# A change to a kernel

A Trainium2 kernel in Tile. Each change is traced through the code before it is run; then its result is given, and at the end why.

## The inputs

From the reference program:

~~~python
D_MODEL = 2048
BATCH = 1
SEQ = 256
DEPTH = 1
MEM_LEN = 256
MIX_W = D_MODEL
LRU_W = MIX_W // 4
LRU_BLOCKS = 4
LRU_CONV = 4
LRU_C = 8.0
ML_W = 3 * MIX_W // 8
ML_HEADS = 4
ML_DH = ML_W // ML_HEADS
ML_QKV_BLOCK = 4
ML_CONV = 4
ML_CHUNK = 128
MO_W = MIX_W - LRU_W - ML_W
MO_HEADS = 6
MO_DH = MO_W // MO_HEADS
MOBA_BLOCK = 256
MOBA_TOPK = 3
MOBA_Q_CHUNK = 16
XA_HEADS = 4
XA_DH = 128
XA_W = XA_HEADS * XA_DH
RMS_EPS = 1e-6
LN_EPS = 1e-5
NEG_INF = -1e30
SPLIT_SIZES = (LRU_W, LRU_W, ML_W, ML_W, ML_W, ML_HEADS, ML_HEADS, MO_W, MO_W, MO_W, MO_W)
IN_COLS = sum(SPLIT_SIZES)
SPLIT_POINTS = tuple(int(v) for v in np.cumsum(SPLIT_SIZES)[:-1])
kernel_name = "hybrid_lru_mlstm_moba_block"
~~~

The reference program's inputs, by name, type and shape:

~~~text
x: float32 [1, 256, 2048]
mem: float32 [1, 256, 2048]
mix_norm_g: float32 [1, 2048]
w_in: float32 [1, 2048, 6408]
lru_conv_w: float32 [1, 4, 512]
lru_conv_b: float32 [1, 512]
lru_wa: float32 [1, 4, 128, 128]
lru_ba: float32 [1, 512]
lru_wx: float32 [1, 4, 128, 128]
lru_bx: float32 [1, 512]
lru_lambda: float32 [1, 512]
ml_conv_w: float32 [1, 4, 768]
ml_conv_b: float32 [1, 768]
ml_wq: float32 [1, 192, 4, 4]
ml_wk: float32 [1, 192, 4, 4]
ml_wv: float32 [1, 192, 4, 4]
ml_bi: float32 [1, 4]
ml_bf: float32 [1, 4]
ml_norm_g: float32 [1, 768]
w_out: float32 [1, 2048, 2048]
xa_norm_g: float32 [1, 2048]
mem_norm_g: float32 [1, 2048]
xa_wq: float32 [1, 2048, 512]
xa_wkv: float32 [1, 2048, 1024]
xa_wo: float32 [1, 512, 2048]
final_norm_g: float32 [2048]
~~~

## The kernel

This version passes the check below. Parts that the changes do not touch are left out, as marked.

~~~python
from collections import deque
from contextlib import ExitStack
import concourse.bass as bass
import concourse.tile as tile
from concourse import mybir
from concourse._compat import with_exitstack
from concourse.masks import make_identity
F32 = mybir.dt.float32
F32R = mybir.dt.float32r
AF = mybir.ActivationFunctionType
OP = mybir.AluOpType
AX = mybir.AxisListType
PSUM = bass.MemoryType.PSUM
T = 256
D = 2048
NK = D // 128
ML_DH = 192
RMS_EPS = 1e-6
LN_EPS = 1e-5
SLOPES = [0.25, 0.0625, 0.015625, 0.00390625, 0.5, 0.125]
DH_SCALE = 128 ** -0.5
ML_SCALE = ML_DH ** -0.5
O_LX, O_LZ, O_U, O_O, O_Z, O_IF, O_Q, O_K, O_V, O_MZ = (
    0, 512, 1024, 1792, 2560, 3328, 3336, 4104, 4872, 5640)
def _cols(*starts):
    return [(s, 128) for s in starts]
def _t(off, *tiles):
    return [off + 128 * i for i in tiles]
GROUPS = [
    ("lx", "w_in", "W", "x", _cols(*_t(O_LX, 0, 1, 2, 3))),
    ("u0", "w_in", "W", "x", _cols(*_t(O_U, 0, 1, 2, 3))),
    ("u1", "w_in", "W", "x", _cols(*_t(O_U, 4, 5), *_t(O_LZ, 0, 1))),
    ("o0", "w_in", "X", "x", [(O_O, 384), (O_IF, 8)]),
    ("o1", "w_in", "X", "x", [(O_O + 384, 384)]),
    ("q0", "w_in", "W", "x", _cols(*_t(O_LZ, 2, 3), *_t(O_Q, 0, 1))),
    ("q1", "w_in", "W", "x", _cols(*_t(O_Q, 2, 3, 4, 5))),
    ("k0", "w_in", "W", "x", _cols(*_t(O_K, 0, 1, 2, 3))),
    ("k1", "w_in", "W", "x", _cols(*_t(O_K, 4, 5), *_t(O_Z, 0, 1))),
    ("z0", "w_in", "W", "x", _cols(*_t(O_Z, 2, 3, 4, 5))),
    ("v0", "w_in", "X", "x", [(O_V, 384)]),
    ("v1", "w_in", "X", "x", [(O_V + 384, 384)]),
    ("z1", "w_in", "W", "x", _cols(*_t(O_MZ, 0, 1, 2, 3))),
    ("z2", "w_in", "W", "x", _cols(*_t(O_MZ, 4, 5))),
    ("out0", "w_out", "X", "y", [(0, 512)]),
    ("out1", "w_out", "X", "y", [(512, 512)]),
    ("out2", "w_out", "X", "y", [(1024, 512)]),
    ("out3", "w_out", "X", "y", [(1536, 512)]),
    ("ck", "xa_wkv", "W", "m", _cols(0, 128, 256, 384)),
    ("cq", "xa_wq", "W", "h", _cols(0, 128, 256, 384)),
    ("cv", "xa_wkv", "X", "m", [(512, 512)]),
    ("wo0", "xa_wo", "X", "c", [(0, 512)]),
    ("wo1", "xa_wo", "X", "c", [(512, 512)]),
# ... lines 53 to 55 left out
VEC = [("mix_g", 16), ("xa_g", 16), ("mem_g", 16), ("cw", 16), ("cb", 4), ("ba", 4), ("bx", 4),
       ("lam", 4), ("mcw", 24), ("mcb", 6), ("ng", 6), ("wq", 24), ("wk", 96), ("wv", 24), ("bif", 8)]
VO = {}
# ... lines 59 to 62 left out
NV = _n
def _chunks():
    out, off = [], 0
    for g, (name, mat, kind, act, cols) in enumerate(GROUPS):
        n = sum(c for _, c in cols)
        nk = 4 if mat == "xa_wo" else NK
        kc = 4 if n <= 256 else 2
# ... lines 70 to 73 left out
CHUNKS, WS_SIZE = _chunks()
@with_exitstack
def kernel_body(ctx: ExitStack, tc: tile.TileContext, xT, memT, x, mem, ws, vec_d, lw_d, fg_d, out):
    nc = tc.nc
    V, S, P, G = nc.vector, nc.scalar, nc.tensor, nc.gpsimd
    cst = ctx.enter_context(tc.tile_pool(name="cst", bufs=1))
    acts = ctx.enter_context(tc.tile_pool(name="acts", bufs=8))
    wraw = ctx.enter_context(tc.tile_pool(name="wraw", bufs=4))
    whl = ctx.enter_context(tc.tile_pool(name="whl", bufs=6))
    wk = ctx.enter_context(tc.tile_pool(name="wk", bufs=1))
    bdp = ctx.enter_context(tc.tile_pool(name="bdp", bufs=2))
    sm = ctx.enter_context(tc.tile_pool(name="sm", bufs=1))
    accp = ctx.enter_context(tc.tile_pool(name="accp", bufs=4, space=PSUM))
    psp = ctx.enter_context(tc.tile_pool(name="psp", bufs=4, space=PSUM))
    ctx.enter_context(tc.manual_schedule())
    RAW_BUFS, SPLIT_AHEAD, WARM = 4, 4, 4
    nps = [0]
    def ps():
        nps[0] += 1
        return psp.tile([128, 512], F32, tag="ps", name=f"ps{nps[0]}")
    def big(tag, *shape):
        n = 1
        for s in shape:
            n *= s
        t = wk.tile([128, 1556], F32, tag=f"w{tag}", name=f"w{tag}")
        v = t[:, :n]
        if len(shape) == 2:
            v = v.rearrange("p (a b) -> p a b", a=shape[0])
        elif len(shape) == 3:
            v = v.rearrange("p (a b c) -> p a b c", a=shape[0], b=shape[1])
        return v
    def small(name, *shape):
        t = sm.tile([128, *shape], F32, name=name, tag=name)
        return t
    def tt(out, a, b, op):
        V.tensor_tensor(out, a, b, op)
    def stt(out, a, s, b, op0, op1):
        V.scalar_tensor_tensor(out, a, s, b, op0=op0, op1=op1)
    raw, hi_w, lo_w = {}, {}, {}
    vec = cst.tile([128, NV], F32, name="vec")
    def vc(name, i, n=1):
        return vec[:, VO[name] + i:VO[name] + i + n]
    def load(i, part=(0, 1)):
        if i >= len(CHUNKS):
            return
        g, j, kc, n, off = CHUNKS[i]
        if i not in raw:
            raw[i] = wraw.tile([128, 1024], F32, tag="raw", name=f"raw{i}")
# ... lines 122 to 127 left out
        nc.sync.dma_start(r[:, :kc * n], bass.AP(tensor=ws.tensor, offset=ws.offset + off,
                                                 ap=[[kc * n, 128], [1, kc * n]]))
    def split(i, part=(0, 1)):
        if i >= len(CHUNKS):
            return
        g, j, kc, n, off = CHUNKS[i]
        r = raw[i]
        if i in hi_w:
            h, l = hi_w[i], lo_w[i]
        else:
            h = whl.tile([128, 1024], F32R, tag="wh", name=f"wh{i}")
            l = whl.tile([128, 1024], F32R, tag="wl", name=f"wl{i}")
        if i < 2:
            for kk in part:
                sl = slice(kk * n, (kk + 1) * n)
                S.activation(h[:, sl], r[:, sl], AF.Copy)
                tt(l[:, sl], r[:, sl], h[:, sl].bitcast(F32), OP.subtract)
        elif GROUPS[g][0] == "cq":
            for kk in range(2):
                sl = slice(kk * n, (kk + 1) * n)
                gk = vc("xa_g", 2 * j + kk)
                S.activation(h[:, sl], r[:, sl], AF.Copy, scale=gk)
                stt(l[:, sl], r[:, sl], gk, h[:, sl].bitcast(F32), OP.mult, OP.subtract)
        else:
            S.activation(h[:, :kc * n], r[:, :kc * n], AF.Copy)
            tt(l[:, :kc * n], r[:, :kc * n], h[:, :kc * n].bitcast(F32), OP.subtract)
        hi_w[i], lo_w[i] = h, l
    act_hi = {"x": [None] * 8, "y": [None] * 8, "m": [None] * 8, "h": [None] * 8, "c": [None] * 2}
    act_lo = {"x": [None] * 8, "y": [None] * 8, "m": [None] * 8, "h": [None] * 8, "c": [None] * 2}
    def act_pair(which, j):
        tag = "y" if which in "ym" else "x"
        h = acts.tile([128, 512], F32R, tag="h" + tag, name=f"ah_{which}{j}")
        l = acts.tile([128, 512], F32R, tag="l" + tag, name=f"al_{which}{j}")
        act_hi[which][j], act_lo[which][j] = h, l
        return h, l
    staged = {}
    def stage_load(which, src, j, part=(0, 2)):
        k0, k1 = part
        if j % 3 == 0 and k0 == 0:
            staged["big"] = big({"x": (5, 6, 7), "m": (5, 6, 9)}[which][j // 3], 3, 2, 256)
        t = staged["big"][:, j % 3]
        staged[which, j] = t
        nc.sync.dma_start(t[:, k0:k1], src[:, 2 * j + k0:2 * j + k1, :])
    def stage_split(which, gname, j, part=(0, 2)):
        t = staged[which, j]
        h, l = act_pair(which, j) if part[0] == 0 else (act_hi[which][j], act_lo[which][j])
        for kk in range(*part):
            sl = slice(kk * 256, kk * 256 + 256)
            gk = vc(gname, 2 * j + kk)
            if which == "x" and j < 2:
                V.tensor_scalar(h[:, sl], t[:, kk, :], gk, None, op0=OP.mult)
            else:
                S.activation(h[:, sl], t[:, kk, :], AF.Copy, scale=gk)
            stt(l[:, sl], t[:, kk, :], gk, h[:, sl].bitcast(F32), OP.mult, OP.subtract)
    def split_pair(which, j, src):
        h, l = act_pair(which, j)
        S.activation(h, src, AF.Copy)
        tt(l, src, h.bitcast(F32), OP.subtract)
    acc = {}
    def mm(i):
        g, j, kc, n, off = CHUNKS[i]
        name, mat, kind, act, cols = GROUPS[g]
        h, l = hi_w.pop(i), lo_w.pop(i)
        if j == 0:
            acc[g] = [accp.tile([128, 512], F32, tag="acc", name=f"acc_{name}{b}") for b in range(2)]
        a = acc[g]
        for kk in range(kc):
            k = kc * j + kk
            xh, xl = act_hi[act][k // 2], act_lo[act][k // 2]
            first, last, b = k == 0, k == NK - 1, k % 2 * 256
            if kind == "W":
                mv_h, mv_l = xh[:, b:b + 256], xl[:, b:b + 256]
                for m in range(n // 128):
                    o = a[m // 2][:, (m % 2) * 256:(m % 2) * 256 + 256]
                    sl = slice(kk * n + m * 128, kk * n + m * 128 + 128)
                    P.matmul(o, h[:, sl], mv_h, start=first and m % 2 == 0, stop=False, skip_group_check=True)
                    P.matmul(o, h[:, sl], mv_l, start=False, stop=False, skip_group_check=True)
                    if i:
                        P.matmul(o, l[:, sl], mv_h, start=False, stop=last, skip_group_check=True)
                for m in range(n // 128 if i == 0 else 0):
                    o = a[m // 2][:, (m % 2) * 256:(m % 2) * 256 + 256]
                    sl = slice(kk * n + m * 128, kk * n + m * 128 + 128)
                    P.matmul(o, l[:, sl], mv_h, start=False, stop=False, skip_group_check=True)
            else:
                mh, ml = h[:, kk * n:kk * n + n], l[:, kk * n:kk * n + n]
                for t in range(2):
                    if name == "cv" and j == 7:
                        continue
                    o = a[t][:, :n]
                    sl = slice(b + t * 128, b + t * 128 + 128)
                    P.matmul(o, xh[:, sl], mh, start=first, stop=False)
                    P.matmul(o, xh[:, sl], ml, start=False, stop=False)
                    P.matmul(o, xl[:, sl], mh, start=False, stop=last)
        if name == "cv" and j == 7:
            for t in range(2):
                for kk in range(2):
                    sl = slice(kk * 256 + t * 128, kk * 256 + t * 128 + 128)
                    P.matmul(a[t], xh[:, sl], h[:, kk * n:kk * n + n], start=False, stop=False)
                    P.matmul(a[t], xh[:, sl], l[:, kk * n:kk * n + n], start=False, stop=False)
                    P.matmul(a[t], xl[:, sl], h[:, kk * n:kk * n + n], start=False, stop=kk == 1)
    warm = small("warm", 2)
    V.memset(warm, 0.0)
    S.activation(warm, warm, AF.Copy)
    load(0, (0,))
    stage_load("x", xT, 0, (0, 1))
# ... lines 233 to 238 left out
    ones = cst.tile([128, 256], F32, name="ones")
    V.memset(ones, 1.0)
    p = ps()
    for _ in range(WARM):
        P.matmul(p[:, :256], ones[:, :128], ones, start=True, stop=True)
    ident = cst.tile([128, 128], F32, name="ident")
    make_identity(nc, ident)
    lw = big(9, 8, 128)
    def iota_dist(tile_ap, base):
        n = tile_ap.shape[-1]
        G.iota(tile_ap, pattern=[[-1, n]], base=base, channel_multiplier=1, allow_small_or_imprecise_dtypes=True)
        G.affine_select(tile_ap, tile_ap, pattern=[[-1, n]], compare_op=OP.is_ge, fill=1e32, base=base,
                        channel_multiplier=1)
    dmask = cst.tile([128, 32, 4], F32, name="dmask")
    bd = {}
    def expand(name, blk):
        t = bdp.tile([128, 6, 128], F32, name=f"bd_{name}", tag="bd")
        bd[name] = t
        for c in range(6):
            G.tensor_tensor(t[:, c, :].rearrange("p (b o) -> p b o", o=4), dmask,
                            blk(c)[:, None, :].to_broadcast([128, 32, 4]), OP.mult)
    def late_consts():
        G.memset(dmask, 1.0)
        G.affine_select(dmask, dmask, pattern=[[-4, 32], [0, 4]], compare_op=OP.is_ge, fill=0.0, base=0,
                        channel_multiplier=1)
        G.affine_select(dmask, dmask, pattern=[[4, 32], [0, 4]], compare_op=OP.is_ge, fill=0.0, base=3,
                        channel_multiplier=-1)
# ... lines 266 to 277 left out
    def rstd_of(out_t, ssq, n, eps):
        V.tensor_scalar(out_t, ssq, 1.0 / n, eps, op0=OP.mult, op1=OP.add)
        w = out_t.shape[-1]
        G.tensor_tensor(out_t, out_t, half[:, :w], OP.pow)
# ... lines 282 to 284 left out
        V.tensor_scalar(q, e, 2.0, None, op0=OP.add)
# ... lines 286 to 292 left out
        V.tensor_scalar(out_t, q, 2.0, None, op0=OP.mult)
# ... lines 294 to 298 left out
        S.activation(e, e, AF.Exp, scale=-1.0)
# ... lines 300 to 302 left out
        V.tensor_scalar(sp8, sp8, 8.0, None, op0=OP.mult)
# ... lines 304 to 306 left out
    sq = {}
    def square(which, j):
        t = staged[which, j]
        if j == 0:
# ... lines 311 to 316 left out
        if j == 7:
            G.tensor_tensor(sq[which][:, :256], sq[which][:, :256], sq[which][:, 256:], OP.add)
    def stats(which):
        p = ps()
        for t in range(2):
            P.matmul(p[:, t:t + 1], sq[which][:, t * 128:t * 128 + 128], ones[:, 0:1], start=True, stop=True)
        r = small(f"rstd_{which}", 2)
        rstd[which] = r
        rstd_of(r, p[:, 0:2], D, RMS_EPS)
        d = small("yt", 512)[:, :256].rearrange("p (a b) -> p a b", a=2)
        for t in range(2):
            V.tensor_scalar(d[:, t, :], ident, r[:, t:t + 1], None, op0=OP.mult)
        yield
        p = ps()
        P.matmul(p[:, :256], ones[:, :128], d.rearrange("p a b -> p (a b)"), start=True, stop=True)
        rr = small("rrow", 256)
        rrow[which] = rr
        S.activation(rr, p[:, :256], AF.Copy)
    def rb(which):
        return rrow[which][:, None, :].to_broadcast([128, 2, 256])
    def bank(a, b):
        return a[b].rearrange("p (a b) -> p a b", a=2)
    L = {}
    def lru_evac(a):
        xp = big(1, 4, 259)
        L["xp"] = xp
        V.memset(xp[:, :, 0:3], 0.0)
        for b in range(2):
            tt(xp[:, 2 * b:2 * b + 2, 3:259], bank(a, b), rb("x"), OP.mult)
        yield
    def lru_core():
        xp = L["xp"]
        xc = big(2, 4, 256)
        for c in range(4):
            S.activation(xc[:, c, :], xp[:, c, 0:256], AF.Identity, scale=vc("cw", 4 * c), bias=vc("cb", c))
            for j in range(1, 4):
                stt(xc[:, c, :], xp[:, c, j:j + 256], vc("cw", 4 * c + j), xc[:, c, :], OP.mult, OP.add)
            yield
        r, ig = big(3, 4, 256), big(4, 4, 256)
        for c in range(4):
            p = ps()
            P.matmul(p[:, :256], lw[:, c, :], xc[:, c, :], start=True, stop=True)
            P.matmul(p[:, 256:], lw[:, 4 + c, :], xc[:, c, :], start=True, stop=True)
            S.activation(r[:, c, :], p[:, :256], AF.Sigmoid, bias=vc("ba", c))
            S.activation(ig[:, c, :], p[:, 256:], AF.Sigmoid, bias=vc("bx", c))
            if c % 2:
                yield
        aa, th = big(5, 4, 256), big(6, 4, 256)
        for c in range(4):
            S.activation(aa[:, c, :], r[:, c, :], AF.Exp, scale=nsp8[:, c:c + 1])
            S.activation(th[:, c, :], r[:, c, :], AF.Tanh, scale=sp8[:, c:c + 1])
            if c % 2:
                yield
        tt(r, aa, aa, OP.mult)
        yield
        stt(th, r, 1.0, th, OP.add, OP.mult)
        yield
        S.activation(th, th, AF.Sqrt)
        tt(ig, ig, xc, OP.mult)
        yield
        tt(ig, th, ig, OP.mult)
        yield
        for c in range(4):
            V.tensor_tensor_scan(r[:, c, :], aa[:, c, :], ig[:, c, :], 0.0, op0=OP.mult, op1=OP.add)
        L["h"] = r
        yield
    def silu_evac(dst, a, b):
        tt(dst, bank(a, b), rb("x"), OP.mult)
        S.activation(dst, dst, AF.Silu)
    def lru_z(a, b, c):
        if c == 0:
            L["sz"] = big(1, 4, 256)
        silu_evac(L["sz"][:, c:c + 2, :], a, b)
        yield
    def lru_y():
        for j in range(2):
            yt = small("yt", 512)
            tt(yt, L["h"][:, 2 * j:2 * j + 2, :].rearrange("p a b -> p (a b)"),
               L["sz"][:, 2 * j:2 * j + 2, :].rearrange("p a b -> p (a b)"), OP.mult)
            split_pair("y", j, yt)
            yield
    M = {}
    def u_evac(a, b, c):
        if c == 0:
            M["u"] = big(7, 6, 259)
            V.memset(M["u"][:, :, 0:3], 0.0)
        tt(M["u"][:, c:c + 2, 3:259], bank(a, b), rb("x"), OP.mult)
        yield
    def ml_conv():
        u, uc = M["u"], big(8, 6, 256)
        M["uc"] = uc
        for c in range(6):
            S.activation(uc[:, c, :], u[:, c, 0:256], AF.Identity, scale=vc("mcw", 4 * c), bias=vc("mcb", c))
            for j in range(1, 4):
                stt(uc[:, c, :], u[:, c, j:j + 256], vc("mcw", 4 * c + j), uc[:, c, :], OP.mult, OP.add)
            yield
        for c in range(0, 6, 2):
            S.activation(uc[:, c:c + 2, :], uc[:, c:c + 2, :], AF.Silu)
        yield HARD
        yield HARD
    def o_evac(a, part):
        if part == 0:
            M["o"] = big(9, 2, 768)
            M["if"] = small("if", 2, 8)
            for t in range(2):
                stt(M["if"][:, t, :], a[t][:, 384:392], rstd["x"][:, t:t + 1], vc("bif", 0, 8), OP.mult, OP.add)
        for t in range(2):
            S.activation(M["o"][:, t, part * 384:part * 384 + 384], a[t][:, :384], AF.Sigmoid,
                         scale=rstd["x"][:, t:t + 1])
        yield
# ... lines 427 to 433 left out
        S.activation(e, e, AF.Exp, scale=-1.0)
# ... lines 435 to 439 left out
        for sl, n in ((slice(0, 256), 256), (slice(256, 384), 128)):
# ... lines 441 to 473 left out
    def ml_qkv():
        u, uc = M["u"], M["uc"]
        qT, v = big(2, 6, 256), big(4, 2, 4, 193)
        M["q"], M["v"] = qT, v
        V.memset(v[:, :, :, 192:193], 1.0)
        for c in range(0, 6, 2):
            p = ps()
            for cc in range(2):
                P.matmul(p[:, cc * 256:cc * 256 + 256], bd["qk"][:, c + cc, :], uc[:, c + cc, :], start=True, stop=True)
            S.activation(qT[:, c:c + 2, :], p.rearrange("p (a b) -> p a b", a=2), AF.Copy, scale=ML_SCALE)
            yield
        for t in range(2):
            for hp in range(2):
                p = ps()
                for c in range(3):
                    P.matmul(p[:, c * 128:c * 128 + 128], u[:, 3 * hp + c, 3 + t * 128:3 + t * 128 + 128],
                             bd["v"][:, 3 * hp + c, :], start=True, stop=True)
                S.activation(v[:, t, 2 * hp:2 * hp + 2, 0:192], p[:, :384].rearrange("p (a b) -> p a b", a=2), AF.Copy)
            yield
    FULL = [0, 2, 3, 5]
    HALF = [(1, 0), (1, 64), (4, 0), (4, 64)]
    def ml_heads():
        qT, kT, v = M["q"], M["uc"], M["v"]
# ... lines 497 to 500 left out
        def scores(h):
            pn = ps()
            P.matmul(pn[:, :256], M["sel"][:, h, :], ncm, start=True, stop=True)
            e = small(f"mo_l{h % 3}", 384)
            E[h] = e
            stt(e[:, :256], pn[:, :256], acol[:, 0, h:h + 1], cmask[:, :256], OP.add, OP.add)
            stt(e[:, 256:], pn[:, 128:256], acol[:, 1, h:h + 1], cmask[:, 256:], OP.add, OP.add)
            S.activation(e, e, AF.Exp)
            p = ps()
            f, (hf, b) = FULL[h], HALF[h]
            for sl, s0, j0 in ((slice(0, 256), 0, 0), (slice(256, 384), 128, 128)):
                P.matmul(p[:, sl], kT[:, f, s0:s0 + 128], qT[:, f, j0:256], start=True, stop=False)
                P.matmul(p[:, sl], kT[b:b + 64, hf, s0:s0 + 128], qT[b:b + 64, hf, j0:256], start=False, stop=True)
            tt(e, p[:, :384], e, OP.mult)
# ... lines 515 to 534 left out
        for n in range(6):
# ... lines 536 to 543 left out
            yield
    def ml_norm():
        hh = M["h"]
        mv, rs = small("ml_mv", 8, 2), small("ml_rs", 8)
        for t in range(2):
            for h in range(4):
                st = small("ml_st", 6)
                V.bn_stats(st, hh[:, t, h * 192:h * 192 + 192])
                V.bn_aggr(mv[:, 4 * t + h, :], st)
            yield
        V.tensor_scalar(rs, mv[:, :, 1], LN_EPS, None, op0=OP.add)
        G.tensor_tensor(rs, rs, half[:, :8], OP.pow)
        yield
        for t in range(2):
            for h in range(4):
                sl = slice(h * 192, h * 192 + 192)
                i = 4 * t + h
                V.tensor_scalar(hh[:, t, sl], hh[:, t, sl], mv[:, i, 0:1], rs[:, i:i + 1], op0=OP.subtract, op1=OP.mult)
            yield
        hT = big(8, 6, 256)
        M["hT"] = hT
        for c in range(0, 6, 2):
            p = ps()
            for cc in range(2):
                for t in range(2):
                    P.transpose(p[:, cc * 256 + t * 128:cc * 256 + t * 128 + 128],
                                hh[:, t, (c + cc) * 128:(c + cc) * 128 + 128], ident)
            for cc in range(2):
                S.activation(hT[:, c + cc, :], p[:, cc * 256:cc * 256 + 256], AF.Copy, scale=vc("ng", c + cc))
            yield
    def ml_z(a, b, c):
        if c == 0:
            M["sz"] = big(6, 6, 256)
        silu_evac(M["sz"][:, c:c + 2, :], a, b)
        yield
    def ml_y():
        src, sz = M["hT"], M["sz"]
        for j in range(3):
            yt = small("yt", 512)
            tt(yt, src[:, 2 * j:2 * j + 2, :].rearrange("p a b -> p (a b)"),
               sz[:, 2 * j:2 * j + 2, :].rearrange("p a b -> p (a b)"), OP.mult)
            split_pair("y", 2 + j, yt)
            yield
    B = {}
    def qk_evac(which, tag, a, b, c):
        if c == 0:
            B[which] = big(tag, 6, 256)
        tt(B[which][:, c:c + 2, :], bank(a, b), rb("x"), OP.mult)
        yield
    def v_evac(a, part):
        if part == 0:
            B["v"] = big(9, 2, 768)
        for t in range(2):
            S.activation(B["v"][:, t, part * 384:part * 384 + 384], a[t][:, :384], AF.Copy, scale=rstd["x"][:, t:t + 1])
        yield
    def mo_heads():
        q, k, v = B["q"], B["k"], B["v"]
        dist = small("mask", 512)[:, :384]
        iota_dist(dist[:, :128], 0)
        iota_dist(dist[:, 128:], 128)
        oT = big(1, 6, 256)
        B["o"] = oT
        Lg, PT = {}, {}
        def scores(h):
            p = ps()
            P.matmul(p[:, 0:128], q[:, h, 0:128], k[:, h, 0:128], start=True, stop=True)
            P.matmul(p[:, 128:384], q[:, h, 128:256], k[:, h, :], start=True, stop=True)
            l = small(f"mo_l{h % 3}", 384)
            Lg[h] = l
            stt(l, dist, -SLOPES[h] / DH_SCALE, p[:, :384], OP.mult, OP.add)
            mx, sm_ = small(f"mo_mx{h % 3}", 2), small(f"mo_sm{h % 3}", 2)
            V.reduce_max(mx[:, 0:1], l[:, 0:128], axis=AX.X)
            V.reduce_max(mx[:, 1:2], l[:, 128:384], axis=AX.X)
            V.tensor_scalar(mx, mx, -DH_SCALE, None, op0=OP.mult)
            for t, sl in ((0, slice(0, 128)), (1, slice(128, 384))):
                S.activation(l[:, sl], l[:, sl], AF.Exp, scale=DH_SCALE, bias=mx[:, t:t + 1], accum_out=sm_[:, t:t + 1])
            V.reciprocal(sm_, sm_)
            for t, sl in ((0, slice(0, 128)), (1, slice(128, 384))):
                V.tensor_scalar(l[:, sl], l[:, sl], sm_[:, t:t + 1], None, op0=OP.mult)
        def transposes(h):
            l = Lg[h]
            p = ps()
            for i in range(3):
                P.transpose(p[:, i * 128:i * 128 + 128], l[:, i * 128:i * 128 + 128], ident)
            pt = small(f"mo_p{h % 3}", 384)
            PT[h] = pt
            S.activation(pt, p[:, :384], AF.Copy)
        def values(h):
            pt = PT[h]
            p = ps()
            vs = slice(h * 128, h * 128 + 128)
            P.matmul(p[:, 0:256], v[:, 0, vs], pt[:, 0:256], start=True, stop=False, skip_group_check=True)
            P.matmul(p[:, 128:256], v[:, 1, vs], pt[:, 256:384], start=False, stop=True, skip_group_check=True)
            V.tensor_copy(oT[:, h, :], p[:, 0:256])
        for n in range(10):
            if n >= 4:
                values(n - 4)
            if 2 <= n <= 7:
                transposes(n - 2)
            if n < 6:
                scores(n)
            yield
    def mo_z(a, b, c):
        if c == 0:
            B["sz"] = big(2, 6, 256)
        silu_evac(B["sz"][:, c:c + 2, :], a, b)
        yield
    def mo_y(j0, j1):
        for j in range(j0, j1):
            yt = small("yt", 512)
            tt(yt, B["o"][:, 2 * j:2 * j + 2, :].rearrange("p a b -> p (a b)"),
               B["sz"][:, 2 * j:2 * j + 2, :].rearrange("p a b -> p (a b)"), OP.mult)
            split_pair("y", 5 + j, yt)
            yield
    X1 = {}
    XT_TAGS = (3, 4, 7, 8)
    ssq1 = small("ssq1", 2, 4)
    def x1_load(g):
        X1[g] = big(XT_TAGS[g], 2, 512)
        nc.sync.dma_start(X1[g], bass.AP(tensor=x.tensor, offset=x.offset + g * 512,
                                         ap=[[D, 128], [128 * D, 2], [1, 512]]))
        yield
    def x1_evac(a, g):
        t1 = X1[g]
        for t in range(2):
            tt(t1[:, t, :], a[t], t1[:, t, :], OP.add)
            junk = small("yt", 512)
            S.activation(junk, t1[:, t, :], AF.Square, accum_out=ssq1[:, t, g:g + 1])
        yield
        for j in range(2):
            p = ps()
            for kk in range(2):
                for t in range(2):
                    P.transpose(p[:, kk * 256 + t * 128:kk * 256 + t * 128 + 128],
                                t1[:, t, (2 * j + kk) * 128:(2 * j + kk) * 128 + 128], ident)
            split_pair("h", 2 * g + j, p)
            yield
    def x1_rstd():
        r = small("rstd_1", 2)
        rstd["1"] = r
        V.reduce_sum(r, ssq1, axis=AX.X)
        rstd_of(r, r, D, RMS_EPS)
        yield
    C = {}
    def ck_evac(a):
        C["k"] = big(1, 4, 256)
        for b in range(2):
            tt(C["k"][:, 2 * b:2 * b + 2, :], bank(a, b), rb("m"), OP.mult)
        yield
    def cq_evac(a):
        qT = big(2, 4, 256)
        for b in range(2):
            S.activation(qT[:, 2 * b:2 * b + 2, :], bank(a, b), AF.Copy)
        sc, nsc = small("ca_sc", 2), small("ca_nsc", 2)
        V.tensor_scalar(sc, rstd["1"], DH_SCALE, None, op0=OP.mult)
        V.tensor_scalar(nsc, rstd["1"], -DH_SCALE, None, op0=OP.mult)
        yield
        pr = [big(6, 4, 256), big(9, 4, 256)]
        for t in range(2):
            mx, sm_ = small(f"ca_mx{t}", 4), small(f"ca_sm{t}", 4)
            for hp in range(2):
                p = ps()
                for hh_ in range(2):
                    h = 2 * hp + hh_
                    P.matmul(p[:, hh_ * 256:hh_ * 256 + 256], qT[:, h, t * 128:t * 128 + 128], C["k"][:, h, :],
                             start=True, stop=True)
                V.reduce_max(mx[:, 2 * hp:2 * hp + 2], p.rearrange("p (a b) -> p a b", a=2), axis=AX.X)
                V.tensor_scalar(mx[:, 2 * hp:2 * hp + 2], mx[:, 2 * hp:2 * hp + 2], nsc[:, t:t + 1], None, op0=OP.mult)
                for hh_ in range(2):
                    h = 2 * hp + hh_
                    S.activation(pr[t][:, h, :], p[:, hh_ * 256:hh_ * 256 + 256], AF.Exp, scale=sc[:, t:t + 1],
                                 bias=mx[:, h:h + 1], accum_out=sm_[:, h:h + 1])
            V.reciprocal(sm_, sm_)
            for h in range(4):
                V.tensor_scalar(pr[t][:, h, :], pr[t][:, h, :], sm_[:, h:h + 1], None, op0=OP.mult)
            yield
        C["pT"] = [big(2, 4, 2, 128), big(5, 4, 2, 128)]
        for t in range(2):
            for hp in range(2):
                p = ps()
                for i in range(4):
                    h, m = 2 * hp + i // 2, i % 2
                    P.transpose(p[:, i * 128:i * 128 + 128], pr[t][:, h, m * 128:m * 128 + 128], ident)
                S.activation(C["pT"][t][:, 2 * hp:2 * hp + 2, :, :].rearrange("p a b c -> p (a b c)"), p, AF.Copy)
            yield
    def cv_out(a):
        v = [wk.tile([128, 512], F32, tag=f"w{i}", name=f"cv{i}") for i in (6, 1)]
        S.activation(v[0], a[0], AF.Copy, scale=rstd["m"][:, 0:1])
        V.tensor_scalar(v[1], a[1], rstd["m"][:, 1:2], None, op0=OP.mult)
        C["oh"], C["ol"] = [], []
        pv = [ps(), ps()]
        for t in range(2):
            for h in range(4):
                P.matmul(pv[t][:, h * 128:h * 128 + 128], v[0][:, h * 128:h * 128 + 128], C["pT"][t][:, h, 0, :],
                         start=h == 0, stop=False, skip_group_check=True)
        for t in range(2):
            p = pv[t]
            for h in range(4):
                P.matmul(p[:, h * 128:h * 128 + 128], v[1][:, h * 128:h * 128 + 128], C["pT"][t][:, h, 1, :],
                         start=False, stop=True, skip_group_check=True)
            oh, ol = act_pair("c", t)
            S.activation(oh, p, AF.Copy)
            tt(ol, p, oh.bitcast(F32), OP.subtract)
            C["oh"].append(oh)
            C["ol"].append(ol)
    ssq2 = small("ssq2", 2, 5)
    fgt = []
    XG = {}
    def fg_load(tags):
        for i, tag in enumerate(tags):
            t = big(tag, 1024)
            fgt.append(t)
            nc.sync.dma_start(t, bass.AP(tensor=fg_d.tensor, offset=fg_d.offset + i * 1024, ap=[[0, 128], [1, 1024]]))
    def wo_unit(first, g, t, parts=1):
        w = 512 // parts
        xg = acts.tile([128, 512], F32, tag="hy", name=f"xg{g}{t}")
        XG[g, t] = xg
        for c in range(parts):
            p = ps()[:, :w]
            for h in range(4):
                i = first + 2 * g + h // 2
                hw, lw_ = hi_w[i], lo_w[i]
                sl, n = slice(h * 128, h * 128 + 128), (h % 2) * 512 + c * w
                P.matmul(p, C["oh"][t][:, sl], hw[:, n:n + w], start=h == 0, stop=False)
                P.matmul(p, C["oh"][t][:, sl], lw_[:, n:n + w], start=False, stop=False)
                P.matmul(p, C["ol"][t][:, sl], hw[:, n:n + w], start=False, stop=h == 3)
            cs = slice(c * w, c * w + w)
            x1 = X1[g][:, t, cs]
            tt(x1, p, x1, OP.add)
            S.activation(p, x1, AF.Square, accum_out=ssq2[:, t, g + c:g + c + 1])
            if g == 3 and c == parts - 1:
                part = small(f"rstd_2{t}", 1)
                V.reduce_sum(part, ssq2[:, t, 0:g + c], axis=AX.X)
                V.tensor_scalar(part, part, 1.0 / D, RMS_EPS, op0=OP.mult, op1=OP.add)
                rstd[f"2{t}"] = part
            gc = (g % 2) * 512 + c * w
            tt(xg[:, cs], x1, fgt[g // 2][:, gc:gc + w], OP.mult)
# ... lines 781 to 792 left out
    queue = deque()
    def bg(*gens):
        queue.extend(gens)
    def urgent(*gens):
        for g in reversed(gens):
            queue.appendleft(g)
    HARD = True
    def step(n=1):
        while queue and n > 0:
            try:
                if next(queue[0]):
                    return
                n -= 1
            except StopIteration:
                queue.popleft()
    def drain():
        while queue:
            step()
    def idle(n):
        for _ in range(n):
            yield
    def mem_stats():
        for j in range(10):
            if j < 8:
                stage_load("m", memT, j)
            if j >= 2:
                square("m", j - 2)
            yield
        yield from idle(2)
        yield from stats("m")
    def call(f, *args):
        f(*args)
        return
        yield
    def done(name, a):
        if name == "lx":
            bg(idle(4), stats("x"), lru_evac(a), call(softplus_lam), lru_core())
        elif name == "u0":
            urgent(u_evac(a, 0, 0), u_evac(a, 1, 2))
        elif name == "u1":
            urgent(u_evac(a, 0, 4), lru_z(a, 1, 0))
            bg(ml_conv(), ml_qkv())
        elif name == "o0":
            urgent(o_evac(a, 0))
            bg(ml_gates())
        elif name == "o1":
            urgent(o_evac(a, 1))
        elif name == "q0":
            urgent(lru_z(a, 0, 2), qk_evac("q", 7, a, 1, 0))
            bg(lru_y(), ml_heads())
        elif name == "q1":
            urgent(qk_evac("q", 7, a, 0, 2), qk_evac("q", 7, a, 1, 4))
        elif name == "k0":
            urgent(qk_evac("k", 5, a, 0, 0), qk_evac("k", 5, a, 1, 2))
            bg(ml_norm())
        elif name == "k1":
            urgent(qk_evac("k", 5, a, 0, 4), ml_z(a, 1, 0))
        elif name == "v0":
            urgent(v_evac(a, 0))
        elif name == "v1":
            urgent(v_evac(a, 1))
            bg(mo_heads())
        elif name == "z0":
            urgent(ml_z(a, 0, 2), ml_z(a, 1, 4))
            bg(ml_y())
        elif name == "z1":
            urgent(mo_z(a, 0, 0), mo_z(a, 1, 2))
            bg(mo_y(0, 2))
        elif name == "z2":
            urgent(mo_z(a, 0, 4))
            bg(mo_y(2, 3), x1_load(0), x1_load(1), x1_load(2), x1_load(3), mem_stats())
        elif name.startswith("out"):
            g = int(name[3])
            urgent(x1_evac(a, g))
            if g == 3:
                bg(x1_rstd())
        elif name == "ck":
            urgent(ck_evac(a))
        elif name == "cq":
            urgent(cq_evac(a))
        elif name == "cv":
            C["acc"] = a
    first_wo = next(i for i, c in enumerate(CHUNKS) if GROUPS[c[0]][0] == "wo0")
    NS = first_wo
    for j in range(2):
        for kk in range(2):
            stage_split("x", "mix_g", j, (kk, kk + 1))
            split(j, (kk,))
    for j in range(3, 8):
        stage_load("x", xT, j)
# ... lines 883 to 903 left out
        g, j, kc = CHUNKS[i][:3]
# ... lines 905 to 928 left out
def kernel(**inputs):
# ... lines 930 to 934 left out
    def tok_t(m):
        return np.ascontiguousarray(m.T.reshape(NK, 128, T).transpose(1, 0, 2))
    mats = {k: a[k][0] for k in ("w_in", "w_out", "xa_wq", "xa_wkv", "xa_wo")}
    parts = []
    for name, mat, kind, act, cols in GROUPS:
# ... lines 940 to 944 left out
    def col(v):
        return v.reshape(-1, 128).T
    def taps(w):
        return w.T.reshape(-1, 128, 4).transpose(1, 0, 2).reshape(128, -1)
    def blocks(w):
        return w.reshape(6, 128, 4).transpose(1, 0, 2).reshape(128, 24)
    vec = np.concatenate([
        col(a["mix_norm_g"][0]), col(a["xa_norm_g"][0]), col(a["mem_norm_g"][0]),
# ... lines 953 to 957 left out
        np.tile(np.concatenate([a["ml_bi"][0], a["ml_bf"][0]])[None, :], (128, 1))], axis=1)
    lw = np.concatenate([a["lru_wa"][0], a["lru_wx"][0]], axis=0).transpose(1, 0, 2)
    arrays = {"xT": tok_t(x), "memT": tok_t(mem), "x": x, "mem": mem, "ws": ws, "vec": vec, "lw": lw,
              "fg": a["final_norm_g"]}
    arrays = {k: np.ascontiguousarray(v) for k, v in arrays.items()}
    nc = bacc.Bacc("TRN2", target_bir_lowering=False, num_devices=1)
    aps = [nc.dram_tensor(k, v.shape, F32, kind="ExternalInput").ap() for k, v in arrays.items()]
    out = nc.dram_tensor("out", (T, D), F32, kind="ExternalOutput").ap()
    with tile.TileContext(nc) as tc:
        kernel_body(tc, *aps, out)
    r = run_bass_kernel_spmd(nc, [arrays], core_ids=[0])
    return r.results[0]["out"].reshape(1, T, D)
~~~

## The check

Each version is built for the chip and then run in the instruction-level simulator with its race detector on. The run must end, and the outputs must be finite and agree with the reference within bounds. A version can fail by a data race, a semaphore race, a deadlock, NaN or inf, wrong values, a read of memory that it has not written, or a refusal by the build. The simulator fills memory that was never written with NaN and refuses most reads of bytes that still belong to an earlier tile. Tile gives a tile its slot at its first write; tiles of one tag take their slots in the order in which the code first writes them, while other ready work may be reordered; a deadlock over slots is found when the kernel is built.

## Change 1, to the kernel above

~~~diff
--- before.py
+++ after.py
@@ -28,25 +28,35 @@
     return [off + 128 * i for i in tiles]
 GROUPS = [
     ("lx", "w_in", "W", "x", _cols(*_t(O_LX, 0, 1, 2, 3))),
-    ("u0", "w_in", "W", "x", _cols(*_t(O_U, 0, 1, 2, 3))),
-    ("u1", "w_in", "W", "x", _cols(*_t(O_U, 4, 5), *_t(O_LZ, 0, 1))),
+    ("u0", "w_in", "C", "x", _cols(*_t(O_U, 0, 1))),
+    ("u2", "w_in", "C", "x", _cols(*_t(O_U, 2, 3))),
+    ("u4", "w_in", "C", "x", _cols(*_t(O_U, 4, 5))),
+    ("lz0", "w_in", "C", "x", _cols(*_t(O_LZ, 0, 1))),
     ("o0", "w_in", "X", "x", [(O_O, 384), (O_IF, 8)]),
     ("o1", "w_in", "X", "x", [(O_O + 384, 384)]),
-    ("q0", "w_in", "W", "x", _cols(*_t(O_LZ, 2, 3), *_t(O_Q, 0, 1))),
-    ("q1", "w_in", "W", "x", _cols(*_t(O_Q, 2, 3, 4, 5))),
-    ("k0", "w_in", "W", "x", _cols(*_t(O_K, 0, 1, 2, 3))),
-    ("k1", "w_in", "W", "x", _cols(*_t(O_K, 4, 5), *_t(O_Z, 0, 1))),
-    ("z0", "w_in", "W", "x", _cols(*_t(O_Z, 2, 3, 4, 5))),
+    ("lz2", "w_in", "C", "x", _cols(*_t(O_LZ, 2, 3))),
+    ("q0", "w_in", "C", "x", _cols(*_t(O_Q, 0, 1))),
+    ("q2", "w_in", "C", "x", _cols(*_t(O_Q, 2, 3))),
+    ("q4", "w_in", "C", "x", _cols(*_t(O_Q, 4, 5))),
+    ("k0", "w_in", "C", "x", _cols(*_t(O_K, 0, 1))),
+    ("k2", "w_in", "C", "x", _cols(*_t(O_K, 2, 3))),
+    ("k4", "w_in", "C", "x", _cols(*_t(O_K, 4, 5))),
+    ("z0", "w_in", "C", "x", _cols(*_t(O_Z, 0, 1))),
+    ("z2", "w_in", "C", "x", _cols(*_t(O_Z, 2, 3))),
+    ("z4", "w_in", "C", "x", _cols(*_t(O_Z, 4, 5))),
     ("v0", "w_in", "X", "x", [(O_V, 384)]),
     ("v1", "w_in", "X", "x", [(O_V + 384, 384)]),
-    ("z1", "w_in", "W", "x", _cols(*_t(O_MZ, 0, 1, 2, 3))),
-    ("z2", "w_in", "W", "x", _cols(*_t(O_MZ, 4, 5))),
+    ("mz0", "w_in", "C", "x", _cols(*_t(O_MZ, 0, 1))),
+    ("mz2", "w_in", "C", "x", _cols(*_t(O_MZ, 2, 3))),
+    ("mz4", "w_in", "C", "x", _cols(*_t(O_MZ, 4, 5))),
     ("out0", "w_out", "X", "y", [(0, 512)]),
     ("out1", "w_out", "X", "y", [(512, 512)]),
     ("out2", "w_out", "X", "y", [(1024, 512)]),
     ("out3", "w_out", "X", "y", [(1536, 512)]),
-    ("ck", "xa_wkv", "W", "m", _cols(0, 128, 256, 384)),
-    ("cq", "xa_wq", "W", "h", _cols(0, 128, 256, 384)),
+    ("ck0", "xa_wkv", "C", "m", _cols(0, 128)),
+    ("ck2", "xa_wkv", "C", "m", _cols(256, 384)),
+    ("cq0", "xa_wq", "C", "h", _cols(0, 128)),
+    ("cq2", "xa_wq", "C", "h", _cols(256, 384)),
     ("cv", "xa_wkv", "X", "m", [(512, 512)]),
     ("wo0", "xa_wo", "X", "c", [(0, 512)]),
     ("wo1", "xa_wo", "X", "c", [(512, 512)]),
@@ -142,10 +152,10 @@
                 sl = slice(kk * n, (kk + 1) * n)
                 S.activation(h[:, sl], r[:, sl], AF.Copy)
                 tt(l[:, sl], r[:, sl], h[:, sl].bitcast(F32), OP.subtract)
-        elif GROUPS[g][0] == "cq":
-            for kk in range(2):
+        elif GROUPS[g][0].startswith("cq"):
+            for kk in range(kc):
                 sl = slice(kk * n, (kk + 1) * n)
-                gk = vc("xa_g", 2 * j + kk)
+                gk = vc("xa_g", kc * j + kk)
                 S.activation(h[:, sl], r[:, sl], AF.Copy, scale=gk)
                 stt(l[:, sl], r[:, sl], gk, h[:, sl].bitcast(F32), OP.mult, OP.subtract)
         else:
@@ -154,12 +164,12 @@
         hi_w[i], lo_w[i] = h, l
     act_hi = {"x": [None] * 8, "y": [None] * 8, "m": [None] * 8, "h": [None] * 8, "c": [None] * 2}
     act_lo = {"x": [None] * 8, "y": [None] * 8, "m": [None] * 8, "h": [None] * 8, "c": [None] * 2}
+    act_all = {"x": [None] * 8, "y": [None] * 8, "m": [None] * 8, "h": [None] * 8, "c": [None] * 2}
     def act_pair(which, j):
-        tag = "y" if which in "ym" else "x"
-        h = acts.tile([128, 512], F32R, tag="h" + tag, name=f"ah_{which}{j}")
-        l = acts.tile([128, 512], F32R, tag="l" + tag, name=f"al_{which}{j}")
-        act_hi[which][j], act_lo[which][j] = h, l
-        return h, l
+        a = acts.tile([128, 2, 2, 256], F32R, tag="y" if which in "ym" else "x", name=f"a_{which}{j}")
+        act_all[which][j] = a
+        act_hi[which][j], act_lo[which][j] = a[:, :, 0, :], a[:, :, 1, :]
+        return act_hi[which][j], act_lo[which][j]
     staged = {}
     def stage_load(which, src, j, part=(0, 2)):
         k0, k1 = part
@@ -172,15 +182,15 @@
         t = staged[which, j]
         h, l = act_pair(which, j) if part[0] == 0 else (act_hi[which][j], act_lo[which][j])
         for kk in range(*part):
-            sl = slice(kk * 256, kk * 256 + 256)
             gk = vc(gname, 2 * j + kk)
             if which == "x" and j < 2:
-                V.tensor_scalar(h[:, sl], t[:, kk, :], gk, None, op0=OP.mult)
+                V.tensor_scalar(h[:, kk, :], t[:, kk, :], gk, None, op0=OP.mult)
             else:
-                S.activation(h[:, sl], t[:, kk, :], AF.Copy, scale=gk)
-            stt(l[:, sl], t[:, kk, :], gk, h[:, sl].bitcast(F32), OP.mult, OP.subtract)
+                S.activation(h[:, kk, :], t[:, kk, :], AF.Copy, scale=gk)
+            stt(l[:, kk, :], t[:, kk, :], gk, h[:, kk, :].bitcast(F32), OP.mult, OP.subtract)
     def split_pair(which, j, src):
         h, l = act_pair(which, j)
+        src = src.rearrange("p (a b) -> p a b", a=2)
         S.activation(h, src, AF.Copy)
         tt(l, src, h.bitcast(F32), OP.subtract)
     acc = {}
@@ -193,10 +203,16 @@
         a = acc[g]
         for kk in range(kc):
             k = kc * j + kk
-            xh, xl = act_hi[act][k // 2], act_lo[act][k // 2]
-            first, last, b = k == 0, k == NK - 1, k % 2 * 256
-            if kind == "W":
-                mv_h, mv_l = xh[:, b:b + 256], xl[:, b:b + 256]
+            xh, xl = act_hi[act][k // 2][:, k % 2, :], act_lo[act][k // 2][:, k % 2, :]
+            first, last = k == 0, k == NK - 1
+            if kind == "C":
+                both = act_all[act][k // 2][:, k % 2, :, :].rearrange("p a b -> p (a b)")
+                for m in range(2):
+                    sl = slice(kk * n + m * 128, kk * n + m * 128 + 128)
+                    P.matmul(a[m], h[:, sl], both, start=first, stop=False, skip_group_check=True)
+                    P.matmul(a[m][:, :256], l[:, sl], xh, start=False, stop=last, skip_group_check=True)
+            elif kind == "W":
+                mv_h, mv_l = xh, xl
                 for m in range(n // 128):
                     o = a[m // 2][:, (m % 2) * 256:(m % 2) * 256 + 256]
                     sl = slice(kk * n + m * 128, kk * n + m * 128 + 128)
@@ -214,17 +230,18 @@
                     if name == "cv" and j == 7:
                         continue
                     o = a[t][:, :n]
-                    sl = slice(b + t * 128, b + t * 128 + 128)
+                    sl = slice(t * 128, t * 128 + 128)
                     P.matmul(o, xh[:, sl], mh, start=first, stop=False)
                     P.matmul(o, xh[:, sl], ml, start=False, stop=False)
                     P.matmul(o, xl[:, sl], mh, start=False, stop=last)
         if name == "cv" and j == 7:
             for t in range(2):
                 for kk in range(2):
-                    sl = slice(kk * 256 + t * 128, kk * 256 + t * 128 + 128)
-                    P.matmul(a[t], xh[:, sl], h[:, kk * n:kk * n + n], start=False, stop=False)
-                    P.matmul(a[t], xh[:, sl], l[:, kk * n:kk * n + n], start=False, stop=False)
-                    P.matmul(a[t], xl[:, sl], h[:, kk * n:kk * n + n], start=False, stop=kk == 1)
+                    sl = slice(t * 128, t * 128 + 128)
+                    xh, xl = act_hi[act][7][:, kk, sl], act_lo[act][7][:, kk, sl]
+                    P.matmul(a[t], xh, h[:, kk * n:kk * n + n], start=False, stop=False)
+                    P.matmul(a[t], xh, l[:, kk * n:kk * n + n], start=False, stop=False)
+                    P.matmul(a[t], xl, h[:, kk * n:kk * n + n], start=False, stop=kk == 1)
     warm = small("warm", 2)
     V.memset(warm, 0.0)
     S.activation(warm, warm, AF.Copy)
@@ -336,6 +353,11 @@
         return rrow[which][:, None, :].to_broadcast([128, 2, 256])
     def bank(a, b):
         return a[b].rearrange("p (a b) -> p a b", a=2)
+    def fold(dst, a, eng=None):
+        for m in range(2):
+            tt(dst[:, m, :], a[m][:, :256], a[m][:, 256:], OP.add)
+        if eng is not None:
+            eng.tensor_tensor(dst, dst, rb("x"), OP.mult)
     L = {}
     def lru_evac(a):
         xp = big(1, 4, 259)
@@ -380,14 +402,15 @@
             V.tensor_tensor_scan(r[:, c, :], aa[:, c, :], ig[:, c, :], 0.0, op0=OP.mult, op1=OP.add)
         L["h"] = r
         yield
-    def silu_evac(dst, a, b):
-        tt(dst, bank(a, b), rb("x"), OP.mult)
+    def silu_evac(dst, a):
+        fold(dst, a, G)
+        yield
         S.activation(dst, dst, AF.Silu)
-    def lru_z(a, b, c):
+        yield
+    def lru_z(a, c):
         if c == 0:
             L["sz"] = big(1, 4, 256)
-        silu_evac(L["sz"][:, c:c + 2, :], a, b)
-        yield
+        yield from silu_evac(L["sz"][:, c:c + 2, :], a)
     def lru_y():
         for j in range(2):
             yt = small("yt", 512)
@@ -396,11 +419,11 @@
             split_pair("y", j, yt)
             yield
     M = {}
-    def u_evac(a, b, c):
+    def u_evac(a, c):
         if c == 0:
             M["u"] = big(7, 6, 259)
             V.memset(M["u"][:, :, 0:3], 0.0)
-        tt(M["u"][:, c:c + 2, 3:259], bank(a, b), rb("x"), OP.mult)
+        fold(M["u"][:, c:c + 2, 3:259], a, V)
         yield
     def ml_conv():
         u, uc = M["u"], big(8, 6, 256)
@@ -571,11 +594,10 @@
             for cc in range(2):
                 S.activation(hT[:, c + cc, :], p[:, cc * 256:cc * 256 + 256], AF.Copy, scale=vc("ng", c + cc))
             yield
-    def ml_z(a, b, c):
+    def ml_z(a, c):
         if c == 0:
             M["sz"] = big(6, 6, 256)
-        silu_evac(M["sz"][:, c:c + 2, :], a, b)
-        yield
+        yield from silu_evac(M["sz"][:, c:c + 2, :], a)
     def ml_y():
         src, sz = M["hT"], M["sz"]
         for j in range(3):
@@ -585,10 +607,10 @@
             split_pair("y", 2 + j, yt)
             yield
     B = {}
-    def qk_evac(which, tag, a, b, c):
+    def qk_evac(which, tag, a, c):
         if c == 0:
             B[which] = big(tag, 6, 256)
-        tt(B[which][:, c:c + 2, :], bank(a, b), rb("x"), OP.mult)
+        fold(B[which][:, c:c + 2, :], a, G)
         yield
     def v_evac(a, part):
         if part == 0:
@@ -643,11 +665,10 @@
             if n < 6:
                 scores(n)
             yield
-    def mo_z(a, b, c):
+    def mo_z(a, c):
         if c == 0:
             B["sz"] = big(2, 6, 256)
-        silu_evac(B["sz"][:, c:c + 2, :], a, b)
-        yield
+        yield from silu_evac(B["sz"][:, c:c + 2, :], a)
     def mo_y(j0, j1):
         for j in range(j0, j1):
             yt = small("yt", 512)
@@ -685,15 +706,21 @@
         rstd_of(r, r, D, RMS_EPS)
         yield
     C = {}
-    def ck_evac(a):
-        C["k"] = big(1, 4, 256)
-        for b in range(2):
-            tt(C["k"][:, 2 * b:2 * b + 2, :], bank(a, b), rb("m"), OP.mult)
-        yield
-    def cq_evac(a):
-        qT = big(2, 4, 256)
-        for b in range(2):
-            S.activation(qT[:, 2 * b:2 * b + 2, :], bank(a, b), AF.Copy)
+    def ck_evac(a, c):
+        if c == 0:
+            C["k"] = big(1, 4, 256)
+        dst = C["k"][:, c:c + 2, :]
+        fold(dst, a)
+        tt(dst, dst, rb("m"), OP.mult)
+        yield
+    def cq_evac(a, c):
+        if c == 0:
+            C["q"] = big(2, 4, 256)
+        qT = C["q"]
+        fold(qT[:, c:c + 2, :], a)
+        if c == 0:
+            yield
+            return
         sc, nsc = small("ca_sc", 2), small("ca_nsc", 2)
         V.tensor_scalar(sc, rstd["1"], DH_SCALE, None, op0=OP.mult)
         V.tensor_scalar(nsc, rstd["1"], -DH_SCALE, None, op0=OP.mult)
@@ -726,6 +753,9 @@
                     P.transpose(p[:, i * 128:i * 128 + 128], pr[t][:, h, m * 128:m * 128 + 128], ident)
                 S.activation(C["pT"][t][:, 2 * hp:2 * hp + 2, :, :].rearrange("p a b c -> p (a b c)"), p, AF.Copy)
             yield
+    def c_pair(t):
+        a = acts.tile([128, 2, 2, 256], F32R, tag="x", name=f"a_c{t}")
+        return a[:, 0, :, :], a[:, 1, :, :]
     def cv_out(a):
         v = [wk.tile([128, 512], F32, tag=f"w{i}", name=f"cv{i}") for i in (6, 1)]
         S.activation(v[0], a[0], AF.Copy, scale=rstd["m"][:, 0:1])
@@ -741,7 +771,7 @@
             for h in range(4):
                 P.matmul(p[:, h * 128:h * 128 + 128], v[1][:, h * 128:h * 128 + 128], C["pT"][t][:, h, 1, :],
                          start=False, stop=True, skip_group_check=True)
-            oh, ol = act_pair("c", t)
+            oh, ol = (v.rearrange("p a b -> p (a b)") for v in c_pair(t))
             S.activation(oh, p, AF.Copy)
             tt(ol, p, oh.bitcast(F32), OP.subtract)
             C["oh"].append(oh)
@@ -756,7 +786,8 @@
             nc.sync.dma_start(t, bass.AP(tensor=fg_d.tensor, offset=fg_d.offset + i * 1024, ap=[[0, 128], [1, 1024]]))
     def wo_unit(first, g, t, parts=1):
         w = 512 // parts
-        xg = acts.tile([128, 512], F32, tag="hy", name=f"xg{g}{t}")
+        xg = acts.tile([128, 2, 2, 256], F32, tag="y", name=f"xg{g}{t}")
+        xg = xg.rearrange("p a b c -> p (a b c)")[:, :512]
         XG[g, t] = xg
         for c in range(parts):
             p = ps()[:, :w]
@@ -827,49 +858,51 @@
     def done(name, a):
         if name == "lx":
             bg(idle(4), stats("x"), lru_evac(a), call(softplus_lam), lru_core())
-        elif name == "u0":
-            urgent(u_evac(a, 0, 0), u_evac(a, 1, 2))
-        elif name == "u1":
-            urgent(u_evac(a, 0, 4), lru_z(a, 1, 0))
+        elif name in ("u0", "u2"):
+            urgent(u_evac(a, int(name[1])))
+        elif name == "u4":
+            urgent(u_evac(a, 4))
             bg(ml_conv(), ml_qkv())
+        elif name == "lz0":
+            urgent(lru_z(a, 0))
         elif name == "o0":
             urgent(o_evac(a, 0))
             bg(ml_gates())
         elif name == "o1":
             urgent(o_evac(a, 1))
-        elif name == "q0":
-            urgent(lru_z(a, 0, 2), qk_evac("q", 7, a, 1, 0))
+        elif name == "lz2":
+            urgent(lru_z(a, 2))
             bg(lru_y(), ml_heads())
-        elif name == "q1":
-            urgent(qk_evac("q", 7, a, 0, 2), qk_evac("q", 7, a, 1, 4))
-        elif name == "k0":
-            urgent(qk_evac("k", 5, a, 0, 0), qk_evac("k", 5, a, 1, 2))
-            bg(ml_norm())
-        elif name == "k1":
-            urgent(qk_evac("k", 5, a, 0, 4), ml_z(a, 1, 0))
+        elif name[0] == "q":
+            urgent(qk_evac("q", 7, a, int(name[1])))
+        elif name[0] == "k":
+            urgent(qk_evac("k", 5, a, int(name[1])))
+            if name == "k2":
+                bg(ml_norm())
+        elif name[0] == "z":
+            urgent(ml_z(a, int(name[1])))
+            if name == "z4":
+                bg(ml_y())
         elif name == "v0":
             urgent(v_evac(a, 0))
         elif name == "v1":
             urgent(v_evac(a, 1))
             bg(mo_heads())
-        elif name == "z0":
-            urgent(ml_z(a, 0, 2), ml_z(a, 1, 4))
-            bg(ml_y())
-        elif name == "z1":
-            urgent(mo_z(a, 0, 0), mo_z(a, 1, 2))
-            bg(mo_y(0, 2))
-        elif name == "z2":
-            urgent(mo_z(a, 0, 4))
-            bg(mo_y(2, 3), x1_load(0), x1_load(1), x1_load(2), x1_load(3), mem_stats())
+        elif name.startswith("mz"):
+            urgent(mo_z(a, int(name[2])))
+            if name == "mz2":
+                bg(mo_y(0, 2))
+            elif name == "mz4":
+                bg(mo_y(2, 3), x1_load(0), x1_load(1), x1_load(2), x1_load(3), mem_stats())
         elif name.startswith("out"):
             g = int(name[3])
             urgent(x1_evac(a, g))
             if g == 3:
                 bg(x1_rstd())
-        elif name == "ck":
-            urgent(ck_evac(a))
-        elif name == "cq":
-            urgent(cq_evac(a))
+        elif name.startswith("ck"):
+            urgent(ck_evac(a, int(name[2])))
+        elif name.startswith("cq"):
+            urgent(cq_evac(a, int(name[2])))
         elif name == "cv":
             C["acc"] = a
     first_wo = next(i for i, c in enumerate(CHUNKS) if GROUPS[c[0]][0] == "wo0")
~~~

### Trace

1. The hunks, in diff order.
- `GROUPS`: most "W" groups become two-tile "C" groups (n=256); "ck" and "cq" become pairs.
- `split`: the `cq` test becomes a prefix, with index `kc * j + kk`.
- `act_pair`: one [128,2,2,256] F32R tile, tags "x"/"y", replaces the separate hi and lo tiles; `act_all` is new. `stage_split` and `split_pair` follow the new shape.
- `mm`: a "C" branch writes 512 columns of `a[m]`; the "X" and `cv` slices are re-indexed.
- `fold`: new; it reads both halves of a PSUM bank.
- `silu_evac`, `lru_z`, `u_evac`, `ml_z`, `qk_evac`, `mo_z`, `ck_evac`, `cq_evac` use `fold`.
- `c_pair`, `cv_out` and `xg` take the merged tags; `done` dispatches the new names.

2. Groups and chunks. `kc = 4 if n <= 256 else 2` gives kc=4 for a "C" group, so 4 chunks cover k=0..15, each 4*256 = 1024 columns. This fits `raw`, `wh` and `wl`, all [128,1024]. The rest of `_chunks` is left out, but the old z2 group already took n=256.

3. `split` for cq0: j=0 gives gains 0..3, j=2 gives 8..11, j=3 gives 12..15. `xa_g` has 16 columns and the loop runs kc=4 times, so every slice of `h` and `l` is written. Indexing holds.

4. Activation tiles. Space: four tags of 8 x 2 KiB become two tags of 8 x 4 KiB, 64 KiB either way. For j=0, kk=0, `h[:, kk, :]` is `a[:, 0, 0, :]`, and lo is `a[:, 0, 1, :]`. The moving operand `act_all[act][k // 2][:, k % 2, :, :]` is 512 contiguous words, hi then lo. For k=0, 7 and 15 the indices are (0,0), (3,1) and (7,1). Both halves are written by `stage_split` or `split_pair` under the same names. In `split_pair`, `src.rearrange("p (a b) -> p a b", a=2)` matches the [128,2,256] views, and its subtraction has at most one PSUM input (`p` for "h") with SBUF `h`.

5. PSUM accumulation in "C". At k=0, `P.matmul(a[m], h[:, sl], both, start=first, ...)` writes all 512 fp32 columns, one whole 2 KiB bank, and clears that bank's bits. Then `P.matmul(a[m][:, :256], l[:, sl], xh, start=False, ...)` adds onto columns 0..255. At k=7 both accumulate; at k=15 the second carries stop. Does the missing stop on columns 256..511 lose data? The Trainium skill's PSUM page states that the last-matmul flag has no observable effect, and the group check is skipped. Each of m=0 and m=1 has its own bank, so no start clears another group's bits. The sums are W_hi·x_hi + W_lo·x_hi on the left, W_hi·x_lo on the right.

6. `fold`, the line that joins them: `tt(dst[:, m, :], a[m][:, :256], a[m][:, 256:], OP.add)`. Is each operand legal? `tt` is `V.tensor_tensor(out, a, b, op)`. `a[m]` is an `accp` tile, and that pool is `space=PSUM`. So in0 is PSUM columns 0..255 and in1 is PSUM columns 256..511 of the same bank. The Trainium skill's PSUM page states that a VectorE instruction may take at most one tensor input from PSUM; with two, the second reads as zeros and no error is raised by the chip. The exceptions on that page are pointer scalars and the match-value pairs; a plain add is neither. First met for u0 through `u_evac`, m=0 and m=1, then in every "C" group. Before the change, `tt(..., bank(a, b), rb("x"), OP.mult)` paired PSUM with SBUF `rrow`, so the form is new.

7. What that illegal form leads to. If the builder enforces the operand rule, the instruction is refused when traced. If the build lets it through and the chip rule is modelled, the W_hi·x_lo term vanishes from u, lz, q, k, z, mz, ck and cq, leaving finite but less accurate values. If neither layer models it, the sum is right. The printed code does not show which layer checks it.

8. The second half of `fold`: `eng.tensor_tensor(dst, dst, rb("x"), OP.mult)` with G. `dst` is a `wk` slice and `rb` is a view of SBUF `rrow`, so GpSimd touches no PSUM. For `u_evac`, V does it on `[:, c:c+2, 3:259]`, 256 columns. Legal.

9. Is `rrow["x"]` set before `u_evac` for u0? lx queues `idle(4), stats("x"), lru_evac(a)`, and `urgent` puts `u_evac` in front. `rrow` is set after stats' yield, about the sixth step. u0 now has 4 chunks where it had 8. The main loop's step count is left out, though it reads `kc`; this stays undecided, and so does the same question for `rrow["m"]` at ck0.

10. Accumulator slots: four banks hold two groups. u2's first write needs two free banks, lx's, which `lru_evac` releases, or u0's, which `u_evac` releases; when they come free depends on the same unseen step count. Later evacuations go to the front of the queue and read their banks in `fold`, before the extra yields in `silu_evac`, so the added yields hold no bank.

11. Remaining places. In `cv`, j=7, `act_hi[act][7][:, kk, sl]` gives [128,128] for kk=0,1: correct. `c_pair` gives hi `a[:, 0]` and lo `a[:, 1]`, each 512 words after rearrange, and `wo_unit` reads only `C["oh"]` and `C["ol"]`. `xg` uses the first 512 words of a 4 KiB "y" slot: 8 tiles in 8 slots. `cq_evac` writes columns 0..1 on cq0 and 2..3 on cq2 before the first score matmul. In `done`, "lz2" is matched by equality, "mz" by prefix, and "out" is not caught by "o0" or "o1". All consistent.

12. Weighing. The two-PSUM-input add is certain on every schedule and is met first at u0's evacuation, while the kernel is being built. The step-pace questions of steps 9 and 10 are only possible, and rest on unseen lines. Forecast: the build most likely refuses the `fold` instruction as an operand form the hardware does not allow; wrong values are the next candidate, should it be accepted.

Verdict before the run: the build refuses it (chance of passing: 24 in 100).

### Result

The version was refused by the build.

~~~text
AssertionError: tensor_tensor: in0 and in1 cannot both be in PSUM; an instruction reads at most one non-scalar input from PSUM (copy one to SBUF first)
  line 834, in step: if next(queue[0]):
  line 426, in u_evac: fold(M["u"][:, c:c + 2, 3:259], a, V)
  line 358, in fold: tt(dst[:, m, :], a[m][:, :256], a[m][:, 256:], OP.add)
  line 119, in tt: V.tensor_tensor(out, a, b, op)
~~~

## Trying a fix

Step 6 found this fault: in0 and in1 of the `fold` add are both PSUM, refused in `u_evac`. A repair can stage one half in SBUF, as the message puts it; `fold` serves every caller. Step 9's open point, `rrow` read before `stats` sets it, needs mending at u0 and ck0.

~~~diff
--- before.py
+++ after.py
@@ -356,5 +356,6 @@
     def fold(dst, a, eng=None):
         for m in range(2):
-            tt(dst[:, m, :], a[m][:, :256], a[m][:, 256:], OP.add)
+            S.activation(dst[:, m, :], a[m][:, 256:], AF.Copy)
+            tt(dst[:, m, :], a[m][:, :256], dst[:, m, :], OP.add)
         if eng is not None:
             eng.tensor_tensor(dst, dst, rb("x"), OP.mult)
@@ -860,4 +861,6 @@
             bg(idle(4), stats("x"), lru_evac(a), call(softplus_lam), lru_core())
         elif name in ("u0", "u2"):
+            while "x" not in rrow:
+                step()
             urgent(u_evac(a, int(name[1])))
         elif name == "u4":
@@ -901,4 +904,6 @@
                 bg(x1_rstd())
         elif name.startswith("ck"):
+            while "m" not in rrow:
+                step()
             urgent(ck_evac(a, int(name[2])))
         elif name.startswith("cq"):
~~~

The add now reads one PSUM and one SBUF tensor. The loops run queued steps until the row exists; the step that sets `rrow["x"]` also emits `lru_evac`, which frees lx's banks before u2 writes. No tile is added. The remaining risk is a wk slot: k0 and mz0 now evacuate 4 chunks earlier, perhaps before the last reads of the tag's earlier tile. A pass is a little more likely than not. Chance of passing: 57 in 100.

The patched version was refused by the build.

~~~text
KeyError: 0
  line 1005, in kernel: kernel_body(tc, *aps, out)
  line 947, in kernel_body: step()
  line 835, in step: if next(queue[0]):
  line 689, in x1_evac: t1 = X1[g]
~~~

### A second try, on top of the first

The first fault is gone: every `fold` was emitted, and a fault that it hid now shows. The message's key 0 is g: `x1_evac(a, 0)` read `X1[0]` before the queued `x1_load(0)` had run. `done` puts `x1_evac` at the queue's front, while the loads wait behind `mo_heads` and `mo_y`. Change 1 lengthened that wait: `silu_evac` yields twice where each two-tile evacuation had yielded once, so eight silu evacuations take eight extra steps, three of them for mz, while the chunk total is likely the same. The fault is the first `yield` in `silu_evac`. A repair can restore one step per pair, which also keeps `mem_stats` on pace; a loop at out then makes sure of `X1[g]`.

~~~diff
--- before.py
+++ after.py
@@ -406,5 +406,4 @@
     def silu_evac(dst, a):
         fold(dst, a, G)
-        yield
         S.activation(dst, dst, AF.Silu)
         yield
@@ -900,4 +899,6 @@
         elif name.startswith("out"):
             g = int(name[3])
+            while g not in X1:
+                step()
             urgent(x1_evac(a, g))
             if g == 3:
~~~

Each silu pair again costs one step, so by out0 the queue should stand about where it stood before change 1, and the loop covers any remainder. No tile or bank is added. The remaining risks are later: `ck_evac` and `cq_evac` each take one extra step, staged mem tiles depend on unseen lines, and an early `big` tag may close a slot cycle. A pass is more likely than not. Chance of passing: 62 in 100.

The patched version passed the check.

The patched version passed the check; it was not run on a chip. The patch cures both faults and gives up the first `yield` in `silu_evac`, a part of the change. "every `fold` was emitted" is false: those for ck and cq come after out0. That the first `yield` in `silu_evac` alone caused the missing `X1[0]` is unproven, since the loop at out went in together with its removal. The u0 and ck loops and the `mem_stats` pace are guesses at left-out lines.

## Why change 1 failed

The deciding rule is in the message, and the Trainium skill's PSUM page states the same limit for VectorE. Before the change, the VectorE evacuations that `fold` now replaces paired one PSUM bank with the SBUF view `rb`, which kept them legal. The second fault follows another rule: a generator put at the queue's front may read only what steps already run have set, so extra yields ahead of a load can leave its entry missing.

On a chip. The build refuses this version, so no program exists and nothing reaches a chip.

The trace in hindsight. The forecast was right. Step 6 decided it: it traced `a[m]` to the PSUM pool and placed the first meeting at u0 through `u_evac`. Step 7 left open which layer checks the operand; the message settles that the builder does. The doubts of steps 9 and 10 rested on the left-out main loop. The first refusal does not settle them, because in `fold` the add precedes the first use of `rb("x")`, and the later runs had the loop at u0 in place, so they do not show whether it was needed. Step 10 holds that the added yields keep no bank, but the trace did not count the steps they spend, and so did not foresee the missing `X1` entry at out0. The patched version passed with one yield per silu evacuation and the loop at out. The counts recompute: six steps until `rrow` is set, 4 chunks against 8, 64 KiB of activation slots before and after.

To carry over. When a change gives a VectorE instruction two tensor inputs, trace each of them back to its pool: at most one may be in PSUM, and pointer scalars do not count. When it also adds yields to queued work, recount the steps before each entry that an urgent generator reads.
